# A change to a kernel

A Trainium2 kernel in raw Bass. Each change is traced through the code before it is run; then its result is given, and at the end why.

## The inputs

From the reference program:

~~~python
D_MODEL = 1024
BATCH = 1
SEQ = 2048
DEPTH = 1
CHUNK = 64
CONV_WIDTH = 3
D_CONV = D_MODEL
HEAD_DIM = 64
N_HEADS = D_MODEL // HEAD_DIM
D_RWKV = N_HEADS * HEAD_DIM
DECAY_RANK = 64
AAA_RANK = 64
VMIX_RANK = 32
GATE_RANK = 128
N_EXPERTS = 32
N_GROUPS = 8
EXPERTS_PER_GROUP = N_EXPERTS // N_GROUPS
TOP_K = 2
D_EXPERT = 512
M_BLK = 128
NORM_EPS = 1e-6
LN_X_EPS = 64e-5
N_PLAIN = 3 * D_CONV + 2 * D_MODEL
N_SHIFT = 3 * D_RWKV + DECAY_RANK + AAA_RANK + GATE_RANK
N_IN = N_PLAIN + N_SHIFT
kernel_name = 'hybrid_conv_rwkv7_grouped_moe_trunk'
_drawn_inputs = setup_inputs
def setup_inputs(seed: int = 0) -> dict:
    key = jax.random.key(seed)
    ks = jax.random.split(key, 32)
    f32 = jnp.float32
    nrm = lambda k, shape, scale: jax.random.normal(k, shape, f32) * scale
    inv = lambda n: float(n) ** -0.5
    return {
        'x': nrm(ks[0], (BATCH, SEQ, D_MODEL), 1.0),
        'c': nrm(ks[1], (BATCH, D_MODEL), 1.0),
        'w_ada': nrm(ks[2], (DEPTH, D_MODEL, 6 * D_MODEL), 0.5 * inv(D_MODEL)),
        'b_ada': nrm(ks[3], (DEPTH, 6 * D_MODEL), 0.01),
        'norm1_gain': 1.0 + nrm(ks[4], (DEPTH, D_MODEL), 0.05),
        'norm2_gain': 1.0 + nrm(ks[5], (DEPTH, D_MODEL), 0.05),
        'w_in': nrm(ks[6], (DEPTH, D_MODEL, N_IN), inv(D_MODEL)),
        'token_mu': jax.random.uniform(ks[7], (DEPTH, N_SHIFT), f32),
        'conv_w': nrm(ks[8], (DEPTH, CONV_WIDTH, D_CONV), inv(CONV_WIDTH)),
        'w0': jnp.linspace(-6.0, -1.0, D_RWKV, dtype=f32)[None, :] + nrm(ks[9], (DEPTH, D_RWKV), 0.1),
        'decay_up': nrm(ks[10], (DEPTH, DECAY_RANK, D_RWKV), 0.1 * inv(DECAY_RANK)),
        'a0': nrm(ks[11], (DEPTH, D_RWKV), 0.1),
        'aaa_up': nrm(ks[12], (DEPTH, AAA_RANK, D_RWKV), 0.5 * inv(AAA_RANK)),
        'gate_up': nrm(ks[13], (DEPTH, GATE_RANK, D_RWKV), inv(GATE_RANK)),
        'k_k': 0.85 + nrm(ks[14], (DEPTH, D_RWKV), 0.05),
        'k_a': 1.0 + nrm(ks[15], (DEPTH, D_RWKV), 0.05),
        'r_k': nrm(ks[16], (DEPTH, N_HEADS, HEAD_DIM), 0.1),
        'ln_x_w': 1.0 + nrm(ks[17], (DEPTH, D_RWKV), 0.05),
        'ln_x_b': nrm(ks[18], (DEPTH, D_RWKV), 0.01),
        'vmix_down': nrm(ks[19], (DEPTH - 1, D_MODEL, VMIX_RANK), inv(D_MODEL)),
        'vmix_up': nrm(ks[20], (DEPTH - 1, VMIX_RANK, D_RWKV), inv(VMIX_RANK)),
        'v0': nrm(ks[21], (DEPTH - 1, D_RWKV), 0.1),
        'w_out': nrm(ks[22], (DEPTH, D_MODEL, D_MODEL), inv(D_MODEL)),
        'w_router': nrm(ks[23], (D_MODEL, N_EXPERTS), inv(D_MODEL)),
        'router_bias': nrm(ks[24], (N_EXPERTS,), 0.01),
        'w_expert_in': nrm(ks[25], (DEPTH, N_EXPERTS, D_MODEL, 2 * D_EXPERT), inv(D_MODEL)),
        'w_expert_out': nrm(ks[26], (DEPTH, N_EXPERTS, D_EXPERT, D_MODEL), inv(D_EXPERT)),
        'final_gain': 1.0 + nrm(ks[27], (D_MODEL,), 0.05),
    }
def setup_inputs(seed=0):
    import zlib
    import numpy as np
    out = dict(_drawn_inputs(seed))
    spreads = {}
    factors = {'decay_up': 8.0,
     'a0': 4.535,
     'k_k': 4.097,
     'k_a': 3.375,
     'ln_x_w': 3.959,
     'ln_x_b': 34.188}
    for name, (base, spread) in spreads.items():
        noise = np.random.default_rng([zlib.crc32(name.encode()), seed]).standard_normal(out[name].shape)
        drawn = base * np.exp(spread * noise) if base else spread * noise
        out[name] = __import__('jax').numpy.asarray(drawn.astype(out[name].dtype))
    for name, factor in factors.items():
        out[name] = (out[name] * factor).astype(out[name].dtype)
    return out
~~~

## The kernel

This version passes the check below. Parts that the changes do not touch are left out, as marked.

~~~python
import math
from contextlib import ExitStack
import concourse.bass as bass
from concourse import mybir
F32 = mybir.dt.float32
I32 = mybir.dt.int32
U32 = mybir.dt.uint32
ALU = mybir.AluOpType
ACT = mybir.ActivationFunctionType
AX = mybir.AxisListType
ds = bass.ds
P = 128
D = 1024
KT = D // P
T = 2048
G = 512
NG = T // G
C = 64
NC = G // C
STEPS = KT * NG
NTILE = T // P
HD = 64
NE = 32
# ... lines 24 to 27 left out
NF = 4
# ... lines 29 to 40 left out
NQ = 18
# ... lines 42 to 62 left out
def build(nc, io, out):
    ctx = ExitStack()
    with ctx:
        names = """consts_ready c_sig cond_ready par_rows par_T par_ready ada_done ada_row ada_T ada_col
        mod_ready xn_ready rw_in parq_step rank_done rank_carry rank_scaled rank_mixed rank_out rank_saved
        cleared ups_in gate_in wa_in gd_in par_step zdec_done zaaa_done sgT_done cum_done norm_done
# ... lines 69 to 79 stand in the diff
        for n in "y8_in o_out".split():
            SL[n] = [ctx.enter_context(nc.semaphore(f"{n}{s}")) for s in range(NF)]
        x_rows_in = SL["x_in"] + SL["x5_in"]
        X_USES = NTILE // 2
        w_in_sem = [ctx.enter_context(nc.semaphore(f"w_{n}_in")) for n, _ in COLS]
        def sb(stack, name, shape, dt=F32):
            return stack.enter_context(nc.sbuf_tensor(name, shape, dt))
        def dram(name, shape, dt=F32):
            return nc.dram_tensor(name, shape, dt, kind="Internal").ap()
# ... lines 89 to 94 left out
        banks = [ctx.enter_context(nc.psum_tensor(f"bank{i}", [P, 512], F32)) for i in range(8)]
        PJ = banks[0:2]
        M0, M1 = banks[2], banks[3]
        SA, SB, SC, SD = banks[4], banks[5], banks[6], banks[7]
# ... lines 99 to 106 left out
        m0Ts = sb(ctx, "m0Ts", [P, HD])
        mlevs = sb(ctx, "mlevs", [P, 5, HD])
        idents = sb(ctx, "idents", [P, HD])
# ... lines 110 to 157 left out
        parQ = sb(p4, "parQ", [P, NQ])
        AR = [sb(p4, f"AR{x}", [P, NC, 2 * HD]) for x in range(2)]
        LTb = [sb(p4, f"LTb{x}", [P, NC, 2 * HD]) for x in range(2)]
        GKb = [sb(p4, f"GKb{x}", [P, NC, 2 * HD]) for x in range(2)]
        Tm = sb(p4, "Tm", [P, NC, HD])
        Qm = [sb(p4, f"Qm{x}", [P, NC, HD]) for x in range(2)]
# ... lines 164 to 179 left out
        conv = [sb(p4, f"conv{x}", [P, G]) for x in range(2)]
        cg = sb(p4, "cg", [P, G])
        chs = sb(p4, "chs", [P, G])
        gg = [sb(p4, f"gg{x}", [P, G]) for x in range(2)]
        bv = [sb(p4, f"bv{x}", [P, G]) for x in range(2)]
        yT = sb(p4, "yT", [P, G])
        mg = sb(p4, "mg", [P, G])
# ... lines 187 to 194 left out
        yc, rs = yT, sq
        sgT = Pinv
        rn = cg
        g1b = sb(ctx, "g1b", [P, D])
        g2b = sb(ctx, "g2b", [P, D])
        fgb = sb(ctx, "fgb", [P, D])
        biasb = sb(ctx, "biasb", [P, NE])
# ... lines 202 to 216 left out
        p5 = ExitStack()
        wo = sb(p5, "wo", [P, KT, D])
        mT = sb(p5, "mT", [P, 2, KT, P])
        x5 = sb(p5, "x5", [P, 2, D])
        x1t = sb(p5, "x1t", [P, 2, D])
# ... lines 222 to 231 stand in the diff
        p6 = ExitStack()
        lg = [sb(p6, f"lg{i}", [P, RW]) for i in range(10)]
        s8 = [sb(p6, f"s8_{i}", [P, NTILE * NGRP]) for i in range(8)]
        s16 = [sb(p6, f"s16_{i}", [P, NTILE]) for i in range(6)]
# ... lines 236 to 269 left out
        w_out = io["w_out"].rearrange("l (k p) n -> p (l k) n", p=P)
        x_rows = io["x"].rearrange("b t d -> (b t) d")
# ... lines 272 to 274 left out
        ada_row_s = ada_s.rearrange("a b -> (a b)").rearrange("(o n) -> o n", o=1)
# ... lines 276 to 279 left out
        ADA_OF = [(4, 5), (6, 7), (8, 9), (10, 11)]
# ... lines 281 to 302 left out
        def wait_evac(eng, i, u):
            if u in evac_at:
                eng.wait_ge(S["gram_evac"], i * NDV + evac_at[u] + 1)
            else:
                eng.wait_ge(S["tok_copied"], i * NTK + tok_at[u] + 1)
        def bank(u):
            return PAIRS[pair_of(u)][u[2]]
        def first(i):
# ... lines 311 to 316 stand in the diff
            return None if isinstance(i, int) and i < 2 else i - 2
        def group(i):
            return i % NG
        @block.sync
        def _(sp):
# ... lines 322 to 382 left out
            def load_step(ct, g, final=False):
# ... lines 384 to 404 left out
                if turn:
                    for j in (6, 7):
                        sp.wait_ge(S["proj_done"], i * 8 + j + 1)
                        load_col(j, ct + 1)
            for g in range(NG):
                load_step(0, g)
            with sp.Fori(1, KT - 1) as ct:
                for g in range(NG):
# ... lines 413 to 431 stand in the diff
                    sp.wait_ge(S["mix_done"], n - 1)
                    sp.wait_ge(S["x1_ready"], n - 1)
                sp.dma_start(mT[:, s], mview[:, :, ds(n * P, P)]).then_inc(SL["mT_in"][s], 16)
                sp.dma_start(x5[:, s], x_rows[ds(n * P, P), :]).then_inc(SL["x5_in"][s], 16)
            def store_x1(n, s):
                sp.wait_ge(S["x1_ready"], n + 1)
                sp.dma_start(x1_s[ds(n * P, P), :], x1t[:, s]).then_inc(SL["x1_out"][s], 16)
# ... lines 439 to 451 stand in the diff
            sp.wait_ge(S["blk_ready"], 1)
            def load_in(n, s):
                e = sp.value_load(blk[0:1, n:n + 1], min_val=0, max_val=NE - 1)
                sp.dma_start(WI[:, s], e_in[0, ds(e, 1), :, :].rearrange("e (k p) n -> p (e k) n", p=P))\
                    .then_inc(SL["wi_in"][s], 16)
# ... lines 457 to 506 left out
        def _(pool):
# ... lines 508 to 510 left out
            nc.gpsimd.iota(iop[:, :], pattern=[[0, P]], base=0, channel_multiplier=1).then_inc(S["patterns"], 1)
            nc.gpsimd.iota(iof[:, :], pattern=[[1, P]], base=0, channel_multiplier=0).then_inc(S["patterns"], 1)
            pool.wait_ge(S["patterns"], 5)
            nc.gpsimd.affine_select(out=ident[:, :], in_=ident[:, :], compare_op=ALU.not_equal, fill=1.0, base=0,
                                    pattern=[[-1, P]], channel_multiplier=1).then_inc(S["patterns"], 1)
            nc.gpsimd.affine_select(out=low[:, :], in_=low[:, :], compare_op=ALU.is_gt, fill=0.0, base=0,
# ... lines 517 to 522 stand in the diff
            nc.gpsimd.iota(reve[:, :].rearrange("p (n e) -> p n e", e=NE), pattern=[[0, NTILE], [-1, NE]],
                           base=NE, channel_multiplier=0, allow_small_or_imprecise_dtypes=True).then_inc(S["patterns"], 1)
            nc.gpsimd.iota(lane[:, :], pattern=[[1, P]], base=0, channel_multiplier=0,
                           allow_small_or_imprecise_dtypes=True).then_inc(S["patterns"], 1)
# ... lines 527 to 545 left out
                nc.gpsimd.tensor_copy(idxs[:, s:s + 1], IDX[:, ds(n, 1)]).then_inc(S["index_col"], 1)
# ... lines 547 to 575 left out
        def _(pe):
            mm, tr = nc.tensor.matmul, nc.tensor.transpose
# ... lines 578 to 582 left out
            def ada(n):
                pe.wait_ge(SL["ada_w"][n % 2], 16 * (n // 2 + 1))
                if n >= 2:
                    pe.wait_ge(S["ada_col"], n - 1)
                bk = (SC, SD)[n % 2]
                for k in range(KT):
                    for j in range(4):
                        ins = mm(bk[32 * j:32 * j + 32, 0:P], cond[:, k, :], adaw[:, n % 2, k, P * j:P * j + P],
                                 start=k == 0, stop=k == KT - 1)
                ins.then_inc(S["ada_done"], 1)
            def ada_columns(n):
                pe.wait_ge(S["ada_row"], n + 1)
                tr((SC, SD)[n % 2][:, P:2 * P], adar[:, n % 2, :], ident[:, :]).then_inc(S["ada_T"], 1)
# ... lines 596 to 622 left out
            for g in range(NG):
                if g + 1 < NG:
                    if g:
                        for n in ADA_OF[g - 1]:
                            ada(n)
# ... lines 628 to 639 stand in the diff
                return i // NG
            def zdec(i):
                pe.wait_ge(S["wa_in"], i * 16 + 16)
                pe.wait_ge(S["ups_in"], tile_no(i) * 32 + 32)
                if not first(i):
                    pe.wait_ge(S["tok_copied"], i * NTK)
                pe.sem_inc(S["pair_go"])
# ... lines 647 to 683 left out
            def centred(q, bk=M1):
                pe.wait_ge(S["yT_copied"], q + 1)
                mm(bk[:, :], center[:, :], yT[:, :], start=True, stop=True).then_inc(S["center_done"], 1)
            def variance(q, bk=M0):
                pe.wait_ge(S["yc_step"], q * 2 + 2)
                mm(bk[:, :], ones_bd[:, :], sq[:, :], start=True, stop=True).then_inc(S["var_done"], 1)
# ... lines 690 to 694 left out
            def proj(i, j):
# ... lines 696 to 698 left out
                elif not first(i):
                    wait_released(j + 6, i - 1)
                    if prior2(i) is not None:
                        pe.wait_ge(S["S_updated"], (i - 1) * NC)
                for k in range(KT):
# ... lines 704 to 710 stand in the diff
                    else:
                        pe.wait_ge(S["gates"], q * 2 + 4)
                    pe.wait_ge(S["S_init"], q + 1)
                    pe.wait_ge(S["gram_evac"], q * NDV + NDV)
                    pe.wait_ge(S["tok_copied"], q * NTK + NTK)
                    pe.wait_ge(S["Q_seeded"], q + 1)
                else:
# ... lines 718 to 752 stand in the diff
                if kind == "Z":
                    return [("LT", 0, b, 0)] if lv == 1 else [("T", lv - 1, b, 0)]
                if kind == "T":
# ... lines 756 to 759 left out
            def by_head(kind, lv, turns, p):
                V3 = vt[:, :].rearrange("p (c t) -> p c t", t=C)
                bks = [bank((kind, lv, b, 0)) for b in range(2)]
                ks = range(4) if kind != "TR" else range(lv % 2 * 2, lv % 2 * 2 + 2)
                for turn in turns:
                    for k in ks:
                        for b in range(2):
                            c, h = 4 * b + k, (turn + b) % 2
                            hp = slice(64 * h, 64 * h + 64)
# ... lines 769 to 802 left out
                    pe.sem_inc(S["pair_go"])
# ... lines 804 to 842 left out
            with pe.Fori(1, STEPS // 2 - 1) as h:
                tail(h * 2, 0)
                head(h * 2 + 1)
                tail(h * 2 + 1, 1)
                head(h * 2 + 2)
# ... lines 848 to 886 stand in the diff
                    if not first(n):
                        pe.wait_ge((S["T_act"], S["T_dve"])[half], NTILE + n)
                    for k in range(4):
                        kk_ = 4 * half + k
                        ins = tr((SA, SB)[half][:, k * P:k * P + P], xn2[:, s, kk_ * P:kk_ * P + P], ident[:, :])
                    ins.then_inc(S["tr_done"], 1)
            def logits(n, s):
                pe.wait_ge(S["T_act"], NTILE + n + 1)
                pe.wait_ge(S["T_dve"], NTILE + n + 1)
                if not first(n):
                    pe.wait_ge(S["logit_copied"], n)
# ... lines 898 to 914 stand in the diff
            pe.wait_ge(S["patterns"], 16)
            mm(PJ[0][:, :], sut[:, :], lg[6][:, :], start=True, stop=True)
            mm(PJ[1][:, :], onesq[:, :], lg[6][:, :], start=True, stop=True).then_inc(S["rank_mm"], 1)
            for j in range(2):
                pe.wait_ge(S["hot_ready"], j + 1)
# ... lines 920 to 980 left out
        def _(act):
# ... lines 982 to 997 left out
            def evac_x(g):
                for k in range(0, KT, 2):
                    act.wait_ge(S["tr_done"], KT * g + k + 1)
                    fn(hT[:, k, g * G:g * G + G], TB[k % 4][:, :], ACT.Identity,
                       scale=modc[:, 0, k:k + 1], bias=modc[:, 1, k:k + 1]).then_inc(S["T_act"], 1)
# ... lines 1003 to 1025 left out
            evac_x(0)
            for g in range(NG):
                if g + 1 < NG:
                    evac_x(g + 1)
# ... lines 1030 to 1050 stand in the diff
                act.wait_ge(S["center_done"], q + 1)
                fn(yc[:, :], bk[:, :], ACT.Copy).then_inc(S["yc_step"], 1)
                fn(sq[:, :], bk[:, :], ACT.Square).then_inc(S["yc_step"], 1)
            def rstd(q, bk=M0):
                act.wait_ge(S["var_done"], q + 1)
                fn(rs[:, :], bk[:, :], ACT.Ln, scale=1.0 / HD, bias=epsc[:, 1:2]).then_inc(S["rs_step"], 1)
                act.wait_ge(S["rs_step"], q * 2 + 1)
                fn(rs[:, :], rs[:, :], ACT.Exp, scale=-0.5).then_inc(S["rs_step"], 1)
            def step(i, p):
# ... lines 1060 to 1110 left out
                def copy_tok(m):
                    ks = slice(m % 2 * 2, m % 2 * 2 + 2)
# ... lines 1113 to 1130 left out
                if q is not None:
                    copy_y(q)
            act.wait_ge(S["cleared"], 5)
            step(0, 0)
            step(1, 1)
            with act.Fori(1, STEPS // 2) as h:
# ... lines 1137 to 1149 stand in the diff
            def norm2(n, s):
                act.wait_ge(S["x1_ready"], n + 1)
                if not first(n):
                    act.wait_ge(S["sumsq"], NTILE + n)
                fn(sq5[:, :], x1t[:, s], ACT.Square, accum_out=st5[:, s, 0:1]).then_inc(S["sumsq"], 1)
# ... lines 1155 to 1158 left out
            def evac5(n, s):
                act.wait_ge(S["tr_done"], 2 * NTILE + n * 2 + 1)
                for k in range(4):
                    ins = fn(h2T[:, s, k, :], SA[:, k * P:k * P + P], ACT.Identity,
                             scale=modc[:, 2, k:k + 1], bias=modc[:, 3, k:k + 1])
                ins.then_inc(S["T_act"], 1)
# ... lines 1165 to 1176 stand in the diff
            def xT_half(n, s):
                act.wait_ge(S["tr_done"], 4 * NTILE + n * 2 + 1)
                if not (isinstance(n, int) and n < 2):
                    act.wait_ge(S["gu_done"], n - 1)
# ... lines 1181 to 1222 left out
        def _(dve):
# ... lines 1224 to 1248 left out
            for h in range(2):
                hp = slice(64 * h, 64 * h + 64)
# ... lines 1251 to 1275 left out
            def ada(n):
                dve.wait_ge(S["ada_done"], n + 1)
                if n >= 2:
                    dve.wait_ge(S["ada_T"], n - 1)
                V.tensor_copy(adar[:, n % 2, :], (SC, SD)[n % 2][:, 0:P]).then_inc(S["ada_row"], 1)
            def ada_columns(n):
                dve.wait_ge(S["ada_T"], n + 1)
                V.tensor_tensor(adaT[:, 4 * n:4 * n + 4].unsqueeze(2),
                                (SC, SD)[n % 2][:, P:2 * P].rearrange("p (j q) -> p j q", q=32)[:, :, 0:1],
                                bT[:, 4 * n:4 * n + 4].unsqueeze(2), ALU.add).then_inc(S["ada_col"], 1)
# ... lines 1286 to 1290 left out
            def evac_x(g):
                for k in range(1, KT, 2):
                    dve.wait_ge(S["tr_done"], KT * g + k + 1)
                    V.tensor_scalar(hT[:, k, g * G:g * G + G], TB[k % 4][:, :], modc[:, 0, k:k + 1],
                                    modc[:, 1, k:k + 1], ALU.mult, ALU.add).then_inc(S["T_dve"], 1)
# ... lines 1296 to 1306 left out
            for n in range(4):
# ... lines 1308 to 1310 left out
                if n:
                    ada_columns(n - 1)
            ada_columns(3)
            dve.wait_ge(S["ada_col"], 4)
            link(V.tensor_scalar(modc[:, 0, :], adaT[:, 8:16], 1.0, None, ALU.add))
# ... lines 1316 to 1323 stand in the diff
                        for n in ADA_OF[g - 1]:
                            ada(n)
                        for n in ADA_OF[g - 1]:
                            ada_columns(n)
# ... lines 1328 to 1339 stand in the diff
            V.tensor_copy(modc[:, 3, :], adaT[:, 24:32])
            dve.wait_ge(S["ada_T"], 13)
            V.tensor_copy(ada48[:, :], SA[0:48, 0:P]).then_inc(S["ada_row"], 1)
            dve.wait_ge(S["rank_saved"], 32 * NG)
            V.memset(T3[:, :, :], 0.0)
# ... lines 1345 to 1374 stand in the diff
                    wait_gram(dve, i - 1, ("TR", 1, 1, 0))
                V.scalar_tensor_tensor(out=t[:, :], in0=PJ[m % 2][:, :], scalar=par[:, q_om:q_om + 1],
                                       in1=T3[:, m, 0:G], op0=ALU.mult, op1=ALU.add).then_inc(S["shifted"], 1)
            def start_seq(q):
                if not first(q):
# ... lines 1380 to 1383 left out
            def step(i, p):
# ... lines 1385 to 1405 left out
                V.tensor_tensor(km[:, :], km[:, :], kt[:, :], ALU.mult).then_inc(S["km_step"], 1)
# ... lines 1407 to 1426 left out
                V.tensor_tensor(AR[p][:, :, 0:HD], c3(rt), Pb[:, :, 1:C + 1], ALU.mult).then_inc(S["operands"], 1)
                V.tensor_copy(pcs[p][:, :], Pb[:, :, C:C + 1].rearrange("p c o -> p (c o)")).then_inc(S["operands"], 1)
                V.tensor_tensor(AR[p][:, :, HD:2 * HD], c3(kk), Pb[:, :, 0:C], ALU.mult).then_inc(S["operands"], 1)
# ... lines 1430 to 1433 left out
                V.tensor_tensor(Bb[:, :, :], c3(kk), c3(Pinv), ALU.mult).then_inc(S["operands"], 1)
                V.tensor_tensor(Kb[:, :, :], c3(km), c3(Pinv), ALU.mult).then_inc(S["operands"], 1)
# ... lines 1436 to 1444 left out
                V.tensor_scalar(cg[:, :], ub[:, 0:G], par[:, Q_CW0:Q_CW0 + 1], None, ALU.mult).then_inc(S["conv_step"], 1)
# ... lines 1446 to 1459 left out
                V.tensor_tensor(conv[p][:, :], cg[:, :], chs[:, :], ALU.mult).then_inc(S["branch"], 1)
                dve.wait_ge(S["gates"], i * 2 + 2)
                dve.wait_ge(S["gup_done"], i + 1)
                V.tensor_tensor(gg[p][:, :], M1[:, :], gg[p][:, :], ALU.mult).then_inc(S["branch"], 1)
                dve.wait_ge(S["bonus_done"], i + 1)
                V.tensor_tensor(bv[p][:, :], M0[:, :], vt[:, :], ALU.mult).then_inc(S["branch"], 1)
                def evacuate(u):
                    kind, lv, b, h = u
                    wait_gram(dve, i, u)
                    bk = bank(u)[:, 0:4 * HD].rearrange("p (c t) -> p c t", t=HD)
# ... lines 1470 to 1475 left out
                        ins = V.tensor_tensor((LTb if kind == "LT" else GKb)[p][:, cs, :],
                                              bank(u)[:, :].rearrange("p (c t) -> p c t", t=P),
                                              over(mN[:, :]), ALU.mult)
                    elif kind == "Z":
                        ins = V.tensor_tensor(Zm[:, cs, :], bk, over(mlevs[:, lv - 1, :]), ALU.mult)
                    elif kind == "T":
                        ins = V.tensor_tensor(Tm[:, cs, :], Tm[:, cs, :], bk, ALU.subtract)
# ... lines 1483 to 1500 stand in the diff
                    V.tensor_tensor(M[:, :, :], M[:, :, :],
                                    pcs[p][:, :].unsqueeze(2).to_broadcast([P, NC, HD]), ALU.mult)\
                        .then_inc(S["hats"], 1)
                for n, (what, name, *more) in enumerate(SCHED):
                    if what == "use" and name != "TR" and 1 in more[1]:
                        for b in range(2):
# ... lines 1507 to 1516 stand in the diff
                            hats(Kb, 5)
                    if what == "hop" and name == "sy" and q is not None and SCHED[n - 1][1] not in ("Z", "LT"):
                        S_update(q, more[0], 1 - p)
            step(0, 0)
            step(1, 1)
            with dve.Fori(1, STEPS // 2) as h:
                step(h * 2, 0)
# ... lines 1524 to 1540 stand in the diff
                    dve.wait_ge(SL["x1_out"][s], (n // 2) * 16)
                    dve.wait_ge(S["sumsq"], NTILE + n - 1)
                    dve.wait_ge(S["xn2_ready"], n - 1)
                for j in range(2):
                    ins = V.tensor_tensor(x1t[:, s, 512 * j:512 * j + 512], banks[2 * s + j][:, :],
# ... lines 1546 to 1549 left out
                V.tensor_tensor(x1t[:, s], x1t[:, s], x5[:, s], ALU.add).then_inc(S["x1_ready"], 1)
            def scale5(n, s):
# ... lines 1552 to 1555 left out
                V.tensor_scalar(xn2[:, s], x1t[:, s], st5[:, s, 2:3], None, ALU.mult).then_inc(S["xn2_ready"], 1)
            def evac5(n, s):
                dve.wait_ge(S["tr_done"], 2 * NTILE + n * 2 + 2)
                for k in range(4):
                    ins = V.tensor_scalar(h2T[:, s, 4 + k, :], SB[:, k * P:k * P + P], modc[:, 2, 4 + k:5 + k],
# ... lines 1561 to 1575 stand in the diff
            for s in range(2):
                dve.wait_ge(SL["xn2_out"][s], 16 * NTILE // 2)
                dve.wait_ge(SL["x1_out"][s], 16 * NTILE // 2)
# ... lines 1579 to 1635 left out
            src, dst = e32[1], e32[2]
            for sh in (1, 2, 4, 8, 16):
                link(TT(dst[:, 32:64], src[:, 32:64], src[:, 32 - sh:64 - sh], ALU.add))
                src, dst = dst, src
# ... lines 1640 to 1643 left out
            V.tensor_copy(blk[0:1, :], bf[0:1, :]).then_inc(S["blk_ready"], 1)
# ... lines 1645 to 1650 left out
            V.tensor_copy(e32[4][0:1, 0:1], s16[0][0:1, 0:1]).then_inc(S["dest_ready"], 1)
# ... lines 1652 to 1662 left out
            V.tensor_copy(IDX[:, :], SD[:, 0:NB]).then_inc(S["idx_ready"], 1)
# ... lines 1664 to 1673 left out
                V.tensor_tensor(gsig[:, s], banks[0][:, :], gsig[:, s], ALU.mult).then_inc(S["silu_ready"], 1)
# ... lines 1675 to 1677 left out
                V.tensor_tensor(actb[:, s], banks[1][:, :], gsig[:, s], ALU.mult).then_inc(S["act_ready"], 1)
# ... lines 1679 to 1730 left out
def kernel(**inputs):
# ... lines 1732 to 1736 left out
    arrays, io = {}, {}
    for name in _INS:
        a = _np.ascontiguousarray(inputs[name])
        arrays[f"in_{name}_dram"] = a
        io[name] = nc.dram_tensor(f"in_{name}_dram", a.shape, _mybir.dt.from_np(a.dtype), kind="ExternalInput").ap()
# ... lines 1742 to 1745 left out
~~~

## The check

Each version is built for the chip and then run in the instruction-level simulator with its race detector on. The run must end, and the outputs must be finite and agree with the reference within bounds. A version can fail by a data race, a semaphore race, a deadlock, NaN or inf, wrong values, a read of memory that it has not written, or a refusal by the build. The simulator fills memory that was never written with NaN and refuses most reads of bytes that still belong to an earlier tile.

## Change 1, to the kernel above

~~~diff
--- before.py
+++ after.py
@@ -69,11 +69,11 @@
         center_done var_done gup_done bonus_done proj_done sg_ready a_ready carry_saved sgT_copied ksq_ready
         norm_max rk_ready rkbd_ready kk_ready b_ready ch_copied u_carry u_made cb_gated x_done u_done s_done
         y_done x_copied u_copied S_updated S_init yT_copied merged_ready merged_out gram_done gram_evac
-        T_seeded Q_half Q_seeded tok_copied wo_in bcast_rows bcast_done bcast_ready mix_done mixed x1_ready
-        xn2_ready logit_done logit_copied aff_ready rank_mm hot_ready idx_mm idx_ready dest_ready blk_ready
-        gu_done sig_ready silu_ready act_ready actT_done actT_ready y2_done y_dve y12 x2_ready o_ready
-        shift_scaled shifted operands gates branch km_step rn_step P_step hats rs_step yc_step post_step
-        conv_step sumsq ln_done rstd tr_done T_act T_dve index_col chain patterns ada_trip pair_go""".split()
+        T_seeded Q_half Q_seeded tok_copied wo_in bcast_rows mix_done mixed x1_ready xn2_ready logit_done
+        logit_copied aff_ready rank_mm hot_ready idx_mm idx_ready dest_ready blk_ready gu_done sig_ready
+        silu_ready act_ready actT_done actT_ready y2_done y_dve y12 x2_ready o_ready shift_scaled shifted
+        operands gates branch km_step rn_step P_step hats rs_step yc_step post_step conv_step sumsq ln_done
+        rstd tr_done T_act T_dve index_col chain patterns ada_trip pair_go""".split()
         S = {n: ctx.enter_context(nc.semaphore(n)) for n in names}
         by_slot = "ada_w x_in mT_in x5_in x1_out xn2_out wi_in wo_e_in xg_in y_out".split()
         SL = {n: [ctx.enter_context(nc.semaphore(f"{n}{s}")) for s in range(2)] for n in by_slot}
@@ -222,10 +222,8 @@
         xn2 = sb(p5, "xn2", [P, 2, D])
         sq5 = sb(p5, "sq5", [P, D])
         st5 = sb(p5, "st5", [P, 2, 4])
+        wr = sb(p5, "wr", [P, KT, NE])
         h2T = sb(p5, "h2T", [P, 2, KT, P])
-        wr = sb(p5, "wr", [P, KT, NE])
-        ones_row = sb(p5, "ones_row", [1, P])
-        brow5 = sb(p5, "brow5", [1, 3 * D + NE])
         p5.close()
         p7 = ExitStack()
         WI = sb(p7, "WI", [P, 2, KT, 2 * DE])
@@ -311,6 +309,8 @@
             return isinstance(i, int) and i == 0
         HEADS = [(slice(0, 64), PJ[0]), (slice(64, 128), PJ[1])]
         Y_HEADS = [(slice(0, 64), M0), (slice(64, 128), M1)]
+        LAST = [(slice(0, 64), SD), (slice(64, 128), SA)]
+        Y_LAST = [(slice(0, 64), SB), (slice(64, 128), SC)]
         def prior(i):
             return None if isinstance(i, int) and i == 0 else i - 1
         def prior2(i):
@@ -413,19 +413,12 @@
                     load_step(ct, g)
             for g in range(NG):
                 load_step(KT - 1, g, final=g == NG - 1)
-            for g in (NG - 2, NG - 1):
+            sp.wait_ge(S["proj_done"], 8 * STEPS)
+            sp.dma_start(wo[:, :, :], w_out).then_inc(S["wo_in"], 16)
+            sp.dma_start(wr[:, :, :], io["w_router"].rearrange("(k p) e -> p k e", p=P)).then_inc(S["wo_in"], 16)
+            def save_merged(g):
                 sp.wait_ge(S["merged_ready"], STEPS - NG + g + 1)
                 sp.dma_start(merged_s[(KT - 1) * P:, g * G:g * G + G], mg[:, :]).then_inc(S["merged_out"], 16)
-            sp.wait_ge(S["merged_out"], 16 * STEPS)
-            sp.dma_start(wo[:, :, :], w_out).then_inc(S["wo_in"], 16)
-            sp.dma_start(wr[:, :, :], io["w_router"].rearrange("(k p) e -> p k e", p=P)).then_inc(S["wo_in"], 16)
-            sp.wait_ge(S["ada_trip"], 16)
-            sp.dma_start(brow5[0:1, 0:D], ada_row_s[:, 2 * D:3 * D]).then_inc(S["bcast_rows"], 16)
-            sp.dma_start(brow5[0:1, D:2 * D], ada_row_s[:, 5 * D:6 * D]).then_inc(S["bcast_rows"], 16)
-            sp.dma_start(brow5[0:1, 2 * D:3 * D], io["final_gain"].rearrange("(o n) -> o n", o=1))\
-                .then_inc(S["bcast_rows"], 16)
-            sp.dma_start(brow5[0:1, 3 * D:3 * D + NE], io["router_bias"].rearrange("(o n) -> o n", o=1))\
-                .then_inc(S["bcast_rows"], 16)
             mview = merged_s.rearrange("(k p) t -> p k t", p=P)
             def load5(n, s):
                 if not (isinstance(n, int) and n < 2):
@@ -439,13 +432,31 @@
             def store_xn2(n, s):
                 sp.wait_ge(S["xn2_ready"], n + 1)
                 sp.dma_start(xn2_s[ds(n * P, P), :], xn2[:, s]).then_inc(SL["xn2_out"][s], 16)
+            sp.wait_ge(S["merged_out"], 16 * (STEPS - NG + 1))
             load5(0, 0)
             load5(1, 1)
-            with sp.Fori(1, NTILE // 2) as h:
+            sp.wait_ge(S["ada_trip"], 16)
+            for dst, row in ((g1b, ada_row_s[:, 2 * D:3 * D]), (g2b, ada_row_s[:, 5 * D:6 * D]),
+                             (fgb, io["final_gain"].rearrange("(o n) -> o n", o=1)),
+                             (biasb, io["router_bias"].rearrange("(o n) -> o n", o=1))):
+                sp.dma_start(dst[:, :], row.to_broadcast([P, row.shape[1]])).then_inc(S["bcast_rows"], 16)
+            save_merged(NG - 2)
+            sp.wait_ge(S["mix_done"], 1)
+            sp.dma_start(mT[:, 0], mview[:, :, 2 * P:3 * P]).then_inc(SL["mT_in"][0], 16)
+            save_merged(NG - 1)
+            sp.wait_ge(S["x1_ready"], 1)
+            sp.dma_start(x5[:, 0], x_rows[2 * P:3 * P, :]).then_inc(SL["x5_in"][0], 16)
+            store_x1(0, 0)
+            sp.wait_ge(S["merged_out"], 16 * STEPS)
+            load5(3, 1)
+            store_xn2(0, 0)
+            store_x1(1, 1)
+            store_xn2(1, 1)
+            with sp.Fori(1, NTILE // 2 - 1) as h:
                 for s in range(2):
-                    store_x1(h * 2 + s - 2, s)
-                    load5(h * 2 + s, s)
-                    store_xn2(h * 2 + s - 2, s)
+                    store_x1(h * 2 + s, s)
+                    load5(h * 2 + s + 2, s)
+                    store_xn2(h * 2 + s, s)
             for s in range(2):
                 store_x1(NTILE - 2 + s, s)
                 store_xn2(NTILE - 2 + s, s)
@@ -517,6 +528,22 @@
                                     pattern=[[-1, P]], channel_multiplier=1).then_inc(S["patterns"], 1)
             nc.gpsimd.affine_select(out=upp[:, :], in_=upp[:, :], compare_op=ALU.is_gt, fill=0.0, base=0,
                                     pattern=[[1, P]], channel_multiplier=-1).then_inc(S["patterns"], 1)
+            def over8(m):
+                return m.unsqueeze(1).to_broadcast([P, NC, HD])
+            def seeds(i, p):
+                wait_evac(pool, i, ("L", 0, 1, 0))
+                nc.gpsimd.tensor_tensor(Tm[:, :, :], Tm[:, :, :], over8(idents[:, :]), ALU.add).then_inc(S["T_seeded"], 1)
+                wait_evac(pool, i, ("LT", 0, 1, 0))
+                nc.gpsimd.tensor_tensor(Qm[p][:, :, :], LTb[p][:, :, HD:2 * HD], over8(m0Ts[:, :]), ALU.mult)\
+                    .then_inc(S["Q_half"], 1)
+                pool.wait_ge(S["Q_half"], i + 1)
+                nc.gpsimd.tensor_tensor(Qm[p][:, :, :], Qm[p][:, :, :], over8(idents[:, :]), ALU.add)\
+                    .then_inc(S["Q_seeded"], 1)
+            seeds(0, 0)
+            seeds(1, 1)
+            with pool.Fori(1, STEPS // 2) as h:
+                seeds(h * 2, 0)
+                seeds(h * 2 + 1, 1)
             pool.wait_ge(S["merged_out"], 16 * STEPS)
             nc.gpsimd.iota(revg[:, :].rearrange("p (n g) -> p n g", g=NGRP), pattern=[[0, NTILE], [-1, NGRP]],
                            base=NGRP, channel_multiplier=0, allow_small_or_imprecise_dtypes=True).then_inc(S["patterns"], 1)
@@ -628,12 +655,16 @@
                         for n in ADA_OF[g - 1]:
                             ada_columns(n)
                     transpose_x(g + 1)
+                if g == NG - 1:
+                    for n in ADA_OF[2]:
+                        ada(n)
+                    for n in ADA_OF[2]:
+                        ada_columns(n)
                 rank(g)
-            for f in (2, 3):
-                for n in ADA_OF[f]:
-                    ada(n)
-                for n in ADA_OF[f]:
-                    ada_columns(n)
+            for n in ADA_OF[3]:
+                ada(n)
+            for n in ADA_OF[3]:
+                ada_columns(n)
             pe.wait_ge(S["ada_col"], 12)
             tr(SA[0:48, 0:P], adaT[:, :], ident[:, :]).then_inc(S["ada_T"], 1)
             def tile_no(i):
@@ -704,7 +735,7 @@
                     ins = mm(PJ[j % 2][:, :], w[:, j, k, :], hT[:, k, ds(group(i) * G, G)],
                              start=k == 0, stop=k == KT - 1)
                 ins.then_inc(S["proj_done"], 1)
-            def seq_x(q, c, p):
+            def seq_x(q, c, p, heads=HEADS):
                 if c == 0:
                     if isinstance(q, int) and q == STEPS - 1:
                         pe.wait_ge(S["yT_copied"], q)
@@ -718,35 +749,35 @@
                     pe.wait_ge(S["S_updated"], q * NC + c)
                     pe.wait_ge(S["u_copied"], q * NC + c)
                 pe.sem_inc(S["pair_go"])
-                for hp, bk in HEADS:
+                for hp, bk in heads:
                     mm(bk[hp, 0:HD], GKb[p][hp, c, HD:2 * HD], tok[p][hp, 0, c, :], start=True, stop=False)
-                for hp, bk in HEADS:
+                for hp, bk in heads:
                     ins = mm(bk[hp, 0:HD], AR[p][hp, c, HD:2 * HD], St[hp, c % 2, :], start=False, stop=True)
                 ins.then_inc(S["x_done"], 1)
-            def seq_u(q, c, p):
+            def seq_u(q, c, p, heads=HEADS):
                 pe.wait_ge(S["x_copied"], q * NC + c + 1)
                 pe.sem_inc(S["pair_go"])
-                for hp, bk in HEADS:
+                for hp, bk in heads:
                     ins = mm(bk[hp, 0:HD], Qm[p][hp, c, :], xs[hp, :], start=True, stop=True)
                 ins.then_inc(S["u_done"], 1)
-            def seq_sy(q, c, p):
+            def seq_sy(q, c, p, heads=HEADS, outs=Y_HEADS):
                 pe.wait_ge(S["u_copied"], q * NC + c + 1)
                 if c:
                     pe.wait_ge(S["S_updated"], q * NC + c)
                 elif not (isinstance(q, int) and q == STEPS - 1):
                     pe.wait_ge(S["branch"], q * 3 + 6)
                 pe.sem_inc(S["pair_go"])
-                for hp, bk in HEADS:
+                for hp, bk in heads:
                     mm(bk[hp, HD:2 * HD], tok[p][hp, 2, c, :], tok[p][hp, 0, c, :], start=True, stop=False)
-                for hp, bk in HEADS:
+                for hp, bk in heads:
                     ins = mm(bk[hp, HD:2 * HD], tok[p][hp, 1, c, :], ut[hp, :], start=False, stop=True)
                 ins.then_inc(S["s_done"], 1)
                 cs = slice(c * C, c * C + C)
-                for hp, bk in Y_HEADS:
+                for hp, bk in outs:
                     mm(bk[hp, cs], tok[p][hp, 0, c, :], GKb[p][hp, c, 0:HD], start=True, stop=False)
-                for hp, bk in Y_HEADS:
+                for hp, bk in outs:
                     mm(bk[hp, cs], ut[hp, :], LTb[p][hp, c, 0:HD], start=False, stop=False)
-                for hp, bk in Y_HEADS:
+                for hp, bk in outs:
                     ins = mm(bk[hp, cs], St[hp, c % 2, :], AR[p][hp, c, 0:HD], start=False, stop=True)
                 ins.then_inc(S["y_done"], 1)
             def operands_of(kind, lv, b):
@@ -848,39 +879,43 @@
             tail(STEPS - 2, 0)
             head(STEPS - 1)
             tail(STEPS - 1, 1)
-            for c in range(NC):
-                seq_x(STEPS - 1, c, 1)
-                seq_u(STEPS - 1, c, 1)
-                if c == 0:
-                    centred(STEPS - 2, SA)
-                seq_sy(STEPS - 1, c, 1)
-                if c == 1:
-                    variance(STEPS - 2, SB)
-            centred(STEPS - 1, SA)
-            variance(STEPS - 1, SB)
-            pe.wait_ge(S["S_updated"], STEPS * NC)
-            pe.wait_ge(S["bcast_rows"], 64)
-            pe.wait_ge(S["cleared"], 6)
-            pe.wait_ge(S["yc_step"], STEPS * 2)
-            pe.wait_ge(S["rs_step"], STEPS * 2 - 1)
-            for n in range(7):
-                wd = 512 if n < 6 else NE
-                if n >= 2:
-                    pe.wait_ge(S["bcast_ready"], n - 1)
-                mm(PJ[n % 2][:, 0:wd], ones_row[0:1, :], brow5[0:1, 512 * n:512 * n + wd], start=True, stop=True)\
-                    .then_inc(S["bcast_done"], 1)
-            pe.wait_ge(S["bcast_ready"], 7)
-            pe.wait_ge(S["wo_in"], 32)
-            def out_half(n, s, j):
-                if j == 0:
+            def out_mm(n, s, j, k):
+                if j == 0 and k == 0:
                     pe.wait_ge(SL["mT_in"][s], uses(n) * 16)
                     if not (isinstance(n, int) and n < 2):
                         pe.wait_ge(S["mixed"], n - 1)
+                ins = mm(banks[2 * s + j][:, :], mT[:, s, k, :], wo[:, k, j * 512:j * 512 + 512],
+                         start=k == 0, stop=k == KT - 1)
+                if j == 1 and k == KT - 1:
+                    ins.then_inc(S["mix_done"], 1)
+            pe.wait_ge(S["S_updated"], (STEPS - 1) * NC)
+            pe.wait_ge(S["yT_copied"], STEPS - 1)
+            pe.wait_ge(S["wo_in"], 32)
+            parts = [(0, 0, j, k) for j in range(2) for k in range(KT)] + [(1, 1, 0, k) for k in range(KT)]
+            for c in range(NC):
+                seq_x(STEPS - 1, c, 1, LAST)
+                out_mm(*parts[3 * c])
+                seq_u(STEPS - 1, c, 1, LAST)
+                if c == 0:
+                    centred(STEPS - 2, M1)
+                if c == 1:
+                    variance(STEPS - 2, M1)
+                out_mm(*parts[3 * c + 1])
+                seq_sy(STEPS - 1, c, 1, LAST, Y_LAST)
+                out_mm(*parts[3 * c + 2])
+            pe.wait_ge(S["rs_step"], STEPS * 2 - 3)
+            for k in range(2):
+                out_mm(1, 1, 1, k)
+            pe.wait_ge(S["S_updated"], STEPS * NC)
+            centred(STEPS - 1, SA)
+            for k in range(2, 4):
+                out_mm(1, 1, 1, k)
+            variance(STEPS - 1, SB)
+            for k in range(4, KT):
+                out_mm(1, 1, 1, k)
+            def out_half(n, s, j):
                 for k in range(KT):
-                    ins = mm(banks[2 * s + j][:, :], mT[:, s, k, :], wo[:, k, j * 512:j * 512 + 512],
-                             start=k == 0, stop=k == KT - 1)
-                if j == 1:
-                    ins.then_inc(S["mix_done"], 1)
+                    out_mm(n, s, j, k)
             def xn_T(n, s):
                 pe.wait_ge(S["xn2_ready"], n + 1)
                 for half in range(2):
@@ -898,17 +933,25 @@
                 for k in range(KT):
                     ins = mm(SC[:, 0:NE], h2T[:, s, k, :], wr[:, k, :], start=k == 0, stop=k == KT - 1)
                 ins.then_inc(S["logit_done"], 1)
-            def out_tile(n, s):
-                out_half(n, s, 0)
-                xn_T(n - 1, 1 - s)
-                out_half(n, s, 1)
-                logits(n - 1, 1 - s)
-            out_half(0, 0, 0)
-            out_half(0, 0, 1)
-            out_tile(1, 1)
-            with pe.Fori(1, NTILE // 2) as h:
+            out_half(2, 0, 0)
+            pe.wait_ge(S["yc_step"], STEPS * 2)
+            pe.wait_ge(S["rs_step"], STEPS * 2 - 1)
+            xn_T(0, 0)
+            out_half(2, 0, 1)
+            logits(0, 0)
+            out_half(3, 1, 0)
+            xn_T(1, 1)
+            out_half(3, 1, 1)
+            logits(1, 1)
+            with pe.Fori(2, NTILE // 2) as h:
                 for s in range(2):
-                    out_tile(h * 2 + s, s)
+                    n = h * 2 + s
+                    out_half(n, s, 0)
+                    xn_T(n - 2, s)
+                    out_half(n, s, 1)
+                    logits(n - 2, s)
+            xn_T(NTILE - 2, 0)
+            logits(NTILE - 2, 0)
             xn_T(NTILE - 1, 1)
             logits(NTILE - 1, 1)
             pe.wait_ge(S["rank_mm"], 1)
@@ -1030,21 +1073,21 @@
                 if g + 2 < NG:
                     norm_x(g + 2)
                 rank(g)
-            def copy_x(q, c):
+            def copy_x(q, c, heads=HEADS):
                 act.wait_ge(S["x_done"], q * NC + c + 1)
-                for hp, bk in HEADS:
+                for hp, bk in heads:
                     ins = fn(xs[hp, :], bk[hp, 0:HD], ACT.Copy, scale=-1.0)
                 ins.then_inc(S["x_copied"], 1)
-            def copy_u(q, c):
+            def copy_u(q, c, heads=HEADS):
                 act.wait_ge(S["u_done"], q * NC + c + 1)
-                for hp, bk in HEADS:
+                for hp, bk in heads:
                     ins = fn(ut[hp, :], bk[hp, 0:HD], ACT.Copy)
                 ins.then_inc(S["u_copied"], 1)
-            def copy_y(q):
+            def copy_y(q, outs=Y_HEADS):
                 act.wait_ge(S["y_done"], q * NC + NC)
                 if not first(q):
                     act.wait_ge(S["merged_ready"], q)
-                for hp, bk in Y_HEADS:
+                for hp, bk in outs:
                     ins = fn(yT[hp, :], bk[hp, :], ACT.Copy)
                 ins.then_inc(S["yT_copied"], 1)
             def centre(q, bk=M1):
@@ -1137,13 +1180,13 @@
                 step(h * 2, 0)
                 step(h * 2 + 1, 1)
             for c in range(NC):
-                copy_x(STEPS - 1, c)
-                copy_u(STEPS - 1, c)
+                copy_x(STEPS - 1, c, LAST)
+                copy_u(STEPS - 1, c, LAST)
                 if c == 0:
-                    centre(STEPS - 2, SA)
+                    centre(STEPS - 2, M1)
                 if c == 1:
-                    rstd(STEPS - 2, SB)
-            copy_y(STEPS - 1)
+                    rstd(STEPS - 2, M1)
+            copy_y(STEPS - 1, Y_LAST)
             act.wait_ge(S["post_step"], STEPS * 4 - 7)
             centre(STEPS - 1, SA)
             rstd(STEPS - 1, SB)
@@ -1165,12 +1208,12 @@
                 act.wait_ge(S["logit_done"], n + 1)
                 fn(aff[:, ds(n * NE, NE)], SC[:, 0:NE], ACT.Copy).then_inc(S["logit_copied"], 1)
             norm2(0, 0)
-            evac5(0, 0)
             norm2(1, 1)
             with act.Fori(1, NTILE // 2) as h:
                 for s in range(2):
-                    evac5(h * 2 + s - 1, 1 - s)
+                    evac5(h * 2 + s - 2, s)
                     norm2(h * 2 + s, s)
+            evac5(NTILE - 2, 0)
             evac5(NTILE - 1, 1)
             act.wait_ge(S["logit_copied"], NTILE)
             fn(aff[:, :], aff[:, :], ACT.Sigmoid).then_inc(S["aff_ready"], 1)
@@ -1316,8 +1359,8 @@
             link(V.tensor_tensor(modc[:, 0, :], modc[:, 0, :], PT[:, Q_N1, :], ALU.mult))
             V.tensor_copy(modc[:, 1, :], adaT[:, 0:8]).then_inc(S["mod_ready"], 1)
             dve.wait_ge(S["mod_ready"], 1)
+            evac_x(0)
             scale_x(1)
-            evac_x(0)
             for g in range(NG):
                 if g + 1 < NG:
                     if g:
@@ -1328,12 +1371,16 @@
                     evac_x(g + 1)
                 if g + 2 < NG:
                     scale_x(g + 2)
+                if g == NG - 1:
+                    for n in ADA_OF[2]:
+                        ada(n)
+                    for n in ADA_OF[2]:
+                        ada_columns(n)
                 rank(g)
-            for f in (2, 3):
-                for n in ADA_OF[f]:
-                    ada(n)
-                for n in ADA_OF[f]:
-                    ada_columns(n)
+            for n in ADA_OF[3]:
+                ada(n)
+            for n in ADA_OF[3]:
+                ada_columns(n)
             dve.wait_ge(S["ada_col"], 12)
             link(V.tensor_scalar(modc[:, 2, :], adaT[:, 32:40], 1.0, None, ALU.add))
             link(V.tensor_tensor(modc[:, 2, :], modc[:, 2, :], PT2[:, 0:8], ALU.mult))
@@ -1345,30 +1392,35 @@
             V.memset(Pb[:, :, 0:1], 1.0).then_inc(S["cleared"], 1)
             V.memset(St[:, :, :], 0.0).then_inc(S["cleared"], 1)
             V.memset(ub[:, :], 0.0).then_inc(S["cleared"], 1)
-            def S_update(q, c, p):
+            def S_update(q, c, p, heads=HEADS):
                 dve.wait_ge(S["s_done"], q * NC + c + 1)
                 if c:
                     dve.wait_ge(S["S_updated"], q * NC + c)
-                for hp, bk in HEADS:
+                for hp, bk in heads:
                     ins = V.scalar_tensor_tensor(out=St[hp, (c + 1) % 2, :], in0=St[hp, c % 2, :],
                                                  scalar=pcs[p][hp, c:c + 1], in1=bk[hp, HD:2 * HD],
                                                  op0=ALU.mult, op1=ALU.add)
                 ins.then_inc(S["S_updated"], 1)
-            def post(q, p):
-                dve.wait_ge(S["rs_step"], q * 2 + 2)
-                dve.wait_ge(S["yc_step"], q * 2 + 1)
-                V.tensor_tensor(yc[:, :], yc[:, :], rs[:, :], ALU.mult).then_inc(S["post_step"], 1)
-                dve.wait_ge(S["post_step"], q * 4 + 1)
-                V.tensor_scalar(yc[:, :], yc[:, :], parQ[:, Q_LNW:Q_LNW + 1], parQ[:, Q_LNB:Q_LNB + 1],
-                                ALU.mult, ALU.add).then_inc(S["post_step"], 1)
-                dve.wait_ge(S["post_step"], q * 4 + 2)
-                V.tensor_tensor(yc[:, :], yc[:, :], bv[p][:, :], ALU.add).then_inc(S["post_step"], 1)
-                dve.wait_ge(S["post_step"], q * 4 + 3)
-                V.tensor_tensor(yc[:, :], yc[:, :], gg[p][:, :], ALU.mult).then_inc(S["post_step"], 1)
-                dve.wait_ge(S["post_step"], q * 4 + 4)
-                if not first(q):
-                    dve.wait_ge(S["merged_out"], q * 16)
-                V.tensor_tensor(mg[:, :], yc[:, :], conv[p][:, :], ALU.add).then_inc(S["merged_ready"], 1)
+            def post(q, p, ks=range(5)):
+                if 0 in ks:
+                    dve.wait_ge(S["rs_step"], q * 2 + 2)
+                    dve.wait_ge(S["yc_step"], q * 2 + 1)
+                    V.tensor_tensor(yc[:, :], yc[:, :], rs[:, :], ALU.mult).then_inc(S["post_step"], 1)
+                if 1 in ks:
+                    dve.wait_ge(S["post_step"], q * 4 + 1)
+                    V.tensor_scalar(yc[:, :], yc[:, :], parQ[:, Q_LNW:Q_LNW + 1], parQ[:, Q_LNB:Q_LNB + 1],
+                                    ALU.mult, ALU.add).then_inc(S["post_step"], 1)
+                if 2 in ks:
+                    dve.wait_ge(S["post_step"], q * 4 + 2)
+                    V.tensor_tensor(yc[:, :], yc[:, :], bv[p][:, :], ALU.add).then_inc(S["post_step"], 1)
+                if 3 in ks:
+                    dve.wait_ge(S["post_step"], q * 4 + 3)
+                    V.tensor_tensor(yc[:, :], yc[:, :], gg[p][:, :], ALU.mult).then_inc(S["post_step"], 1)
+                if 4 in ks:
+                    dve.wait_ge(S["post_step"], q * 4 + 4)
+                    if not first(q):
+                        dve.wait_ge(S["merged_out"], q * 16)
+                    V.tensor_tensor(mg[:, :], yc[:, :], conv[p][:, :], ALU.add).then_inc(S["merged_ready"], 1)
             def mixed(i, m, t, q_om):
                 dve.wait_ge(S["shift_scaled"], i * 3 + m + 1)
                 if m == 2 and not first(i):
@@ -1483,18 +1535,6 @@
                     else:
                         ins = V.tensor_tensor(Qm[p][:, cs, :], Qm[p][:, cs, :], bk, ALU.subtract)
                     ins.then_inc(S["gram_evac"], 1)
-                def over8(m):
-                    return m.unsqueeze(1).to_broadcast([P, NC, HD])
-                def seed_T():
-                    wait_evac(dve, i, ("L", 0, 1, 0))
-                    V.tensor_tensor(Tm[:, :, :], Tm[:, :, :], over8(idents[:, :]), ALU.add).then_inc(S["T_seeded"], 1)
-                def seed_Q():
-                    wait_evac(dve, i, ("LT", 0, 1, 0))
-                    V.tensor_tensor(Qm[p][:, :, :], LTb[p][:, :, HD:2 * HD], over8(m0Ts[:, :]), ALU.mult)\
-                        .then_inc(S["Q_half"], 1)
-                    dve.wait_ge(S["Q_half"], i + 1)
-                    V.tensor_tensor(Qm[p][:, :, :], Qm[p][:, :, :], over8(idents[:, :]), ALU.add)\
-                        .then_inc(S["Q_seeded"], 1)
                 def hats(M, n):
                     dve.wait_ge(S["operands"], i * 5 + 2)
                     dve.wait_ge(S["operands"], i * 5 + n)
@@ -1507,10 +1547,6 @@
                             evacuate((name, more[0], b, 0))
                             if b == 0 and name in ("Z", "LT") and SCHED[n + 1][1] == "sy" and q is not None:
                                 S_update(q, SCHED[n + 1][2], 1 - p)
-                        if name == "L":
-                            seed_T()
-                        if name == "LT":
-                            seed_Q()
                         if name == "Q" and more[0] == 1:
                             hats(Bb, 4)
                         if name == "Q" and more[0] == 2:
@@ -1524,17 +1560,12 @@
                 step(h * 2 + 1, 1)
             start_seq(STEPS - 1)
             for c in range(NC):
-                S_update(STEPS - 1, c, 1)
-            dve.wait_ge(S["branch"], STEPS * 3)
-            post(STEPS - 2, 0)
-            post(STEPS - 1, 1)
-            V.memset(ones_row[0:1, :], 1.0).then_inc(S["cleared"], 1)
-            for n in range(7):
-                dve.wait_ge(S["bcast_done"], n + 1)
-                dst = [g1b, g1b, g2b, g2b, fgb, fgb, biasb][n]
-                wd, at_ = (512, 512 * (n % 2)) if n < 6 else (NE, 0)
-                V.tensor_copy(dst[:, at_:at_ + wd], PJ[n % 2][:, 0:wd]).then_inc(S["bcast_ready"], 1)
-            dve.wait_ge(S["bcast_ready"], 7)
+                S_update(STEPS - 1, c, 1, LAST)
+                if c == 0:
+                    dve.wait_ge(S["branch"], STEPS * 3)
+                if 2 <= c < 7:
+                    post(STEPS - 2, 0, [c - 2])
+            dve.wait_ge(S["bcast_rows"], 64)
             def residual(n, s):
                 dve.wait_ge(S["mix_done"], n + 1)
                 if not (isinstance(n, int) and n < 2):
@@ -1561,15 +1592,16 @@
                                           modc[:, 3, 4 + k:5 + k], ALU.mult, ALU.add)
                 ins.then_inc(S["T_dve"], 1)
             residual(0, 0)
+            post(STEPS - 1, 1)
             scale5(0, 0)
-            evac5(0, 0)
             residual(1, 1)
             scale5(1, 1)
             with dve.Fori(1, NTILE // 2) as h:
                 for s in range(2):
-                    evac5(h * 2 + s - 1, 1 - s)
+                    evac5(h * 2 + s - 2, s)
                     residual(h * 2 + s, s)
                     scale5(h * 2 + s, s)
+            evac5(NTILE - 2, 0)
             evac5(NTILE - 1, 1)
             dve.wait_ge(S["aff_ready"], 1)
             dve.wait_ge(S["patterns"], 16)
~~~

### Trace

1. Diff in order.
 - Semaphores: bcast_done and bcast_ready go.
 - p5: wr moves ahead of h2T; ones_row and brow5 go.
 - LAST = SD/SA and Y_LAST = SB/SC appear.
 - SP: wo and wr load after proj_done; load5(0), load5(1) come early; four broadcast DMAs write g1b, g2b, fgb, biasb; save_merged is interleaved; the loop becomes Fori(1, 7).
 - Pool: seeds() takes over Tm and Qm seeding from DVE.
 - PE and DVE: ADA_OF[2] moves ahead of rank(3).
 - PE: out_mm parts are interleaved with the last sequence; centred and variance of STEPS-2 use M1; xn_T and logits lag two tiles.
 - ACT: same bank swaps; evac5 lags two tiles.
 - DVE: evac_x(0) precedes scale_x(1); post is split; post(31) follows residual(0).

2. Numbers: STEPS = 32, NC = 8, NG = 4, NTILE = 16. `parts` has 24 entries: 0-7 are tile 0 on bank 0 (PJ[0]), 8-15 tile 0 on bank 1 (PJ[1]), 16-23 tile 1 on bank 2 (M0). Chunk c takes 3c to 3c+2, so mix_done reaches 1 in c=5 and M0 is first written in c=5. Bank 3 (M1) is written only after the loop.

3. Are PJ and M0 free for out_mm? PE first waits `S_updated (STEPS-1)*NC` = 248, which follows the last read of sequence 30 in PJ, and `yT_copied` 31, which follows copy_y(30) reading M0 and M1. Branch products of step 31 in M0/M1 preceded y(30) by the `branch` wait in seq_sy. Free.

4. Are SA to SD free for sequence 31? seq_x at c=0 waits gram_evac and tok_copied through step 31, so the gram banks are evacuated. x and u use columns 0:64 of SD rows 0-63 and SA rows 64-127, s uses 64:128. Each accumulation group ends before the next start in that bank, and x(c+1) waits S_updated and u waits x_copied. The y groups in SB and SC complete one chunk at a time. The two heads sit in different banks, so two row tiles never share one. No start flag breaks an open group.

5. M1: centred(30, M1) at c=0, read by centre; variance waits yc_step 62, so that read is over; rstd reads M1; PE waits `rs_step` ≥ 61 before out_mm(1,1,1,0). rs_step 61 is exactly the Ln of q=30 (2·30+1). The neighbouring out_mm go to banks 0-2, so no collision with ACT.

6. End of sequence: S_updated 256 closes the last SA read, then centred(31, SA) waits yT_copied 32, which closes SB and SC. variance goes to SB after yc_step 64. xn_T(0) rewrites SA and SB after yc_step 64 and rs_step 63. logits(0) rewrites SC, whose last reader was copy_y(31). Ordered.

7. Does the split post deadlock? DVE runs post(30) parts 0-4 at c=2..6. Part 0 needs rs_step 62 from ACT after c=1, which needs variance after seq_u(1). Part 4 waits merged_out 30·16. Only steps 30 and 31 are left to save_merged, in either version, so stores 0-29 belong to load_step. merged_ready 31 then lets copy_y(31) go; besides its own earlier S_updated, DVE's S_update(7) needs only s_done. It moves.

8. SP: wait 16·29 before load5(0), load5(1). Merged tokens 0-255 belong to group 0, whose last row block is step 28, the 29th store. Can store 30 help meet 464? Its merged_ready 30 comes after DVE waits merged_out 29·16, so no. Tile 2 (256-383) and tile 3 are still group 0; tile 4 loads after merged_out 512. save_merged(2) waits merged_ready 31, given at c=6; then mix_done 1. save_merged(3) waits merged_ready 32 from post(31), which needs residual(0) (mix_done 1, x5, bcast_rows 64) and rs_step 64. PE reaches variance(31) without tile 2's data. No cycle.

9. load5(3): mix_done 2 after out_mm(1,1,1,7); x1_ready 2 from residual(1), which follows post(31) and scale5(0). scale5(0) needs norm2(0), which ACT reaches after rstd(31). store_xn2(0), store_x1(1), store_xn2(1) follow. The SP loop stores 2..13 and loads 4..15; the tail stores 14, 15. x1_out reaches 8 uses per slot, matching `16 * NTILE // 2`.

10. Steady state at n=8: PE out_half needs mixed 7 (residual(6)), then xn_T(6) needs xn2_ready 7, out_half j=1, logits(6) needs both evac5(6). DVE runs evac5(6), residual(8), scale5(8); ACT runs evac5(6), norm2(8). DVE's evac5(6) needs only xn_T(6), and so does ACT's up to its T_act; ACT's then waits logit_done 7. scale5(8) overwrites xn2 slot 0 after evac5(6) waited tr_done 46, so xn_T(6) has read it. h2T slot 0 is rewritten by evac5(8), whose tr_done follows logits(6) on PE, and MATMULs complete in program order (the Trainium skill's TensorE page). Tail: loops end at evac5(13), then 14, 15 on ACT, DVE and PE. Counts agree.

11. Pool seeds: operands are all SBUF, legal for GpSimd, and partition-wise, so the Q7 cores read only their own partitions. Q_half is waited for between the two Qm writes. Is Qm[p] still read by seq_u(i-2)? Pool waits LT evacuation of step i; DVE issues that after S_update(i-2, 7), which waits s_done after seq_u. LTb[p] is overwritten at step i+2, after sequence i, which waited Q_seeded i+1. Closed.

12. Does DVE read Tm or Qm before Pool seeds? DVE subtracts a gram product. The semaphores T_seeded and Q_seeded keep their counts, and old DVE code waited even on its own Q_half, so readers needed an explicit order then as well. seq_x shows the Q_seeded wait; the wait of the gram matmuls and lines 1470-1475 are left out. This stays open on the page.

13. Overlay: wo, mT, x5 and wr now land while p4 buffers yT, St, Qm live. wo 32 KiB, mT and x5 8 KiB each, x1t 8, xn2 8 make 64 KiB; sq5 4, wr 1 KiB after it. hT is KT·T·4 = 64 KiB and the eight columns w another 32 KiB; both are dead at proj_done 256. The gate and the move of wr fit that layout, but its lines are left out. g1b to biasb are in ctx, outside p5.

14. Broadcast DMAs: a [1, N] DRAM row with step 0 as source, which the Trainium skill's DMA page allows ("A source may repeat"). Four times 16 gives 64, awaited by DVE before residual. brow5 and ones_row have no reader left, and `cleared 6` goes with them.

15. ADA: PE and DVE both place 8, 9 before rank(3), 10, 11 after, in the same order as for g=1, 2. SC/SD reuse keeps `ada_col n-1` and adar reuse keeps `ada_T n-1`. The SP loads of ada_w are left out; a load of 8 or 9 placed after rank(3)'s stores would hang, and nothing printed shows that.

16. Weighing: every printed chain closes. The riskiest new access is the early wo/mT/x5/wr write over hT and w, closed as far as printed by `sp.wait_ge(S["proj_done"], 8 * STEPS)`; next is Pool's Tm/Qm seeding, closed by T_seeded and Q_seeded. Remaining doubt lies in left-out lines. The forecast is a pass.

Verdict before the run: it passes the check (chance of passing: 73 in 100).

### Result

The version passed the check. It also gave the right result on a Trainium2 chip.

## Why change 1 passed

A near version failed with a data race:

~~~text
PsumBankConflict: PSUM bank conflict (core 0): PE WRITE(bank6) and the earlier DVE READ(bank6) both use PSUM bank 6, partitions 0-31, and nothing orders them: the earlier instruction is DVE instruction #116 and engine PE is only synchronized with DVE instructions through #113.
Prior Instruction I-8175 : DVE TensorTensor wait:S[ada_T]>=9 out=[dt.float32@adaT_set+32:[[48, 128], [1, 4]]] in=[dt.float32@bank6_set+128:[[512, 128], [32, 4]], dt.float32@bT_set+32:[[48, 128], [1, 4]]] op=AluOpType.add  update:S[ada_col]++1
[cut]
~~~

From that version to this one:

~~~diff
--- before.py
+++ after.py
@@ -656,5 +656,5 @@
                             ada_columns(n)
                     transpose_x(g + 1)
-                else:
+                if g == NG - 1:
                     for n in ADA_OF[2]:
                         ada(n)
@@ -1372,5 +1372,5 @@
                 if g + 2 < NG:
                     scale_x(g + 2)
-                else:
+                if g == NG - 1:
                     for n in ADA_OF[2]:
                         ada(n)
~~~

The place most easily broken is the ada handshake, which works by count: PE's `ada(n)` waits `pe.wait_ge(S["ada_col"], n - 1)` before rewriting SC or SD. That means "columns n-2 are read" only if DVE runs each n once, in PE's order. `if g == NG - 1:` on both engines keeps that: 8 and 9 run once, at g=3.

In the near version the `else:` on PE follows `if g + 1 < NG`, so it also means g=3 only. On DVE it follows `if g + 2 < NG`, so it runs at g=2 and again at g=3. DVE then does 8, 9, 8, 9 while PE does 8, 9. The second pass finds its waits already met; its columns(8) is the 11th `ada_col` increment.

The message fits: the DVE TensorTensor with `wait:S[ada_T]>=9` and output `adaT_set+32` is columns(8), reading bank6, which is SC (8 % 2 = 0). The PE write is not named. Likely it is `ada(10)`, also in SC, whose wait of 9 was met by the first columns(8), leaving the repeated read unordered.

The rule comes from code and message: a counted wait does not order what the other engine does after the increment it counts. The Trainium skill's PSUM page calls such a bank overlap a hardware error; the near version on a chip was not run.

The trace in hindsight. The forecast was right. Step 15 decided it: "PE and DVE both place 8, 9 before rank(3), 10, 11 after", kept by `ada_col n-1` and `ada_T n-1`. It did not test how often each engine's branch runs, and step 16 ranked other accesses as riskier.

Step 2 says "Bank 3 (M1) is written only after the loop"; that holds for `out_mm` alone, since `centred(STEPS - 2, M1)` writes it at c=0 and `variance` at c=1, as step 5 itself says. The other counts hold.

Steps 12 (Tm and Qm readers), 13 (overlay layout) and 15 (ada_w loads) rested on left-out lines; the pass settles these for the simulator, and the right chip result shows no harm in that run.

To carry over. When a block of a counted handshake between two engines is moved under a branch of a loop, list for each engine the trips on which that branch runs, and check that both run the block equally often and in the same order.
